# A change to a kernel

A Trainium2 kernel in raw Bass. Each change is traced through the code before it is run; then its result is given, and at the end why.

## The inputs

From the reference program:

~~~python
D_MODEL = 1024
BATCH = 1
SEQ = 512
DEPTH = 1
HEAD_DIM = 64
FOX_HEADS = 8
SWA_Q_HEADS = 8
SWA_KV_HEADS = 2
SWA_GROUP = SWA_Q_HEADS // SWA_KV_HEADS
WINDOW = 128
Q_BLOCK = 128
ROPE_THETA = 10000.0
D_FF = -(-8 * D_MODEL // (3 * 256)) * 256
DEEPNORM_ALPHA = (2 * DEPTH) ** 0.25
DEEPNORM_BETA = (8 * DEPTH) ** -0.25
LN_EPS = 1e-5
FOX_W = FOX_HEADS * HEAD_DIM
SWA_QW = SWA_Q_HEADS * HEAD_DIM
SWA_KVW = SWA_KV_HEADS * HEAD_DIM
IN_COLS = 3 * FOX_W + FOX_HEADS + SWA_QW + 2 * SWA_KVW + 2 * D_MODEL
kernel_name = "fox_swa_sink_gated_hybrid_deepnorm"
_drawn_inputs = setup_inputs
def setup_inputs(seed: int = 0) -> dict:
    key = jax.random.key(seed)
    ks = jax.random.split(key, 16)
    L = DEPTH
    nrm = jax.random.normal
    x = nrm(ks[0], (BATCH, SEQ, D_MODEL), jnp.float32)
    col_scale = jnp.concatenate([
        jnp.ones((2 * FOX_W,), jnp.float32),
        jnp.full((FOX_W,), DEEPNORM_BETA, jnp.float32),
        jnp.ones((FOX_HEADS + SWA_QW + SWA_KVW,), jnp.float32),
        jnp.full((SWA_KVW,), DEEPNORM_BETA, jnp.float32),
        jnp.ones((2 * D_MODEL,), jnp.float32)])
    w_in = nrm(ks[1], (L, D_MODEL, IN_COLS), jnp.float32) * (D_MODEL ** -0.5) * col_scale
    b_forget = 1.0 + 0.1 * nrm(ks[2], (L, FOX_HEADS), jnp.float32)
    attn_sinks = 0.5 * nrm(ks[3], (L, SWA_Q_HEADS), jnp.float32)
    w_o_fox = nrm(ks[4], (L, FOX_W, D_MODEL), jnp.float32) * (FOX_W ** -0.5)
    w_o_swa = nrm(ks[5], (L, SWA_QW, D_MODEL), jnp.float32) * (SWA_QW ** -0.5)
    w_out = nrm(ks[6], (L, D_MODEL, D_MODEL), jnp.float32) * (D_MODEL ** -0.5) * DEEPNORM_BETA
    ln1_g = 1.0 + 0.02 * nrm(ks[7], (L, D_MODEL), jnp.float32)
    ln1_b = 0.02 * nrm(ks[8], (L, D_MODEL), jnp.float32)
    w_gate = nrm(ks[9], (L, D_MODEL, D_FF), jnp.float32) * (D_MODEL ** -0.5)
    w_up = nrm(ks[10], (L, D_MODEL, D_FF), jnp.float32) * (D_MODEL ** -0.5)
    w_down = nrm(ks[11], (L, D_FF, D_MODEL), jnp.float32) * (D_FF ** -0.5) * DEEPNORM_BETA
    ln2_g = 1.0 + 0.02 * nrm(ks[12], (L, D_MODEL), jnp.float32)
    ln2_b = 0.02 * nrm(ks[13], (L, D_MODEL), jnp.float32)
    return {"x": x, "w_in": w_in, "b_forget": b_forget, "attn_sinks": attn_sinks,
            "w_o_fox": w_o_fox, "w_o_swa": w_o_swa, "w_out": w_out,
            "ln1_g": ln1_g, "ln1_b": ln1_b, "w_gate": w_gate, "w_up": w_up,
            "w_down": w_down, "ln2_g": ln2_g, "ln2_b": ln2_b}
def setup_inputs(seed=0):
    import zlib
    import numpy as np
    out = dict(_drawn_inputs(seed))
    spreads = {}
    factors = {'b_forget': 64.0,
     'attn_sinks': 31.676,
     'ln1_g': 2.756,
     'ln1_b': 2.87,
     'ln2_g': 8.362,
     'ln2_b': 7.942}
    for name, (base, spread) in spreads.items():
        noise = np.random.default_rng([zlib.crc32(name.encode()), seed]).standard_normal(out[name].shape)
        drawn = base * np.exp(spread * noise) if base else spread * noise
        out[name] = __import__('jax').numpy.asarray(drawn.astype(out[name].dtype))
    for name, factor in factors.items():
        out[name] = (out[name] * factor).astype(out[name].dtype)
    return out
~~~

## The kernel

This version passes the check below. Parts that the changes do not touch are left out, as marked.

~~~python
from contextlib import ExitStack
import numpy as np
import concourse.bass as bass
from concourse import mybir
ALU = mybir.AluOpType
ACT = mybir.ActivationFunctionType
F32 = mybir.dt.float32
F32R = mybir.dt.float32r
BF16 = mybir.dt.bfloat16
AX_X = mybir.AxisListType.X
P = 128
SEQ = 512
D = 1024
D_FF = 2816
HD = 64
HEADS = 8
FOX_W = HEADS * HD
# ... lines 18 to 22 left out
TB = SEQ // P
KC = D // P
FT = D_FF // P
N_KS = 0
N_QS = (1, 2, 4, 5)
N_VF = 3
N_QF = 6
N_KF = 10
N_V = 14
N_G = 18
N_WO = 34
N_WOUT = 42
N_FF = 50
N_DN = N_FF + 2 * FT
SLABS = N_DN + FT
VF_W = KV_W + HEADS
FIRST = 4
RAW = 2
SPL = 4
# ... lines 42 to 59 stand in the diff
    return [a for a in range(UNITS) if unit_step(a) + stage == n]
def proj_bank(n):
    if n in ROPE_SLABS:
        return ROPE_BANKS[ROPE_SLABS.index(n)]
    if n < N_V:
        return 0 if n % 2 else 7
    return 1 if n >= 30 and n % 2 == 0 else 0
def score_regions(a):
    if a < 8:
        return [(2, 0, 128, 0, 0), (2, 128, 256, 0, 128), (3, 0, 256, 1, 384), (3, 256, 256, 2, 640)]
    return [(2, 0, 128, 0, 0), (3, 0, 256, 0, 128), (2, 128, 384, 0, 384), (4, 0, 512, 0, 768)]
def key_regions(a):
    if a < 8:
        return [(0, 256), (256, 256), (512, 256), (768, 128)]
    return [(0, 512), (512, 384), (1024, 256), (896, 128)]
def pt_parts(a):
    return [(5, 512), (6, 384)] if a < 8 else [(5, 512), (6, 512), (7, 256)]
def probT_parts_before(a):
# ... lines 78 to 83 left out
def program(nc, xT, x, slabs, vf_slab, rope, sel, b_forget, sinks, ln1_g, ln1_b, ln2_g, ln2_b, out):
    ctx = ExitStack()
    with ctx:
        base = -(-nc.sbuf_base // 64) * 64
        def at(name, kb, shape, dt=F32):
            return nc.alloc_sbuf_tensor_at(name, shape, dt, offset=base + int(kb * 1024))
# ... lines 90 to 99 left out
        x_raw = at("x_raw", 32, [P, KC, SEQ])
        q_s = at("q_s", 32, [P, HEADS, SEQ], F32R)
        kh_s = at("kh_s", 48, [P, 2, SEQ], F32R)
        kl_s = at("kl_s", 52, [P, SEQ], F32R)
        v_s = at("v_s", 54, [P, TB, 2, 2 * HD], F32R)
        rope1 = [at("rope1_even", 58, [P, SEQ]), at("rope1_odd", 146, [P, SEQ])]
        rope2 = at("rope2", 60, [P, SEQ])
        rope3 = at("rope3", 62, [P, SEQ])
        gates = at("gates", 32, [P, KC, 2, SEQ])
        hTh = at("hTh", 32, [P, KC, SEQ], F32R)
        hTl = at("hTl", 48, [P, KC, SEQ], F32R)
        kh_f = at("kh_f", 64, [P, HEADS, SEQ], F32R)
        kl_f = at("kl_f", 80, [P, 4, SEQ], F32R)
        q_f = at("q_f", 88, [P, HEADS, SEQ], F32R)
        v_f = at("v_f", 104, [P, TB, HEADS, 2 * HD], F32R)
        o_f = at("o_f", 88, [P, 4, 2, SEQ], F32R)
        o_s = at("o_s", 120, [P, 4, 2, SEQ], F32R)
        res = at("res", 64, [P, TB, D])
# ... lines 118 to 126 stand in the diff
        mt1 = at("mt1", 136, [P, SEQ])
        mt2 = at("mt2", 138, [P, SEQ])
        mg = at("mg", 140, [P, 2, SEQ])
        raw = at("raw", 151, [P, RAW * D])
        sh = at("sh", 159, [P, SPL * D + 64], F32R)
        sl = at("sl", 175.25, [P, SPL * D + 64], F32R)
# ... lines 133 to 138 stand in the diff
        mask_b = at("mask_b", 200.25, [P, 2 * P], BF16)
        o_low = at("o_low", 200.75, [P, SEQ])
        o_sum = at("o_sum", 202.75, [P, SEQ])
        sel_sb = at("sel_sb", 204.75, [32, HEADS])
        bf_sb = at("bf_sb", 204.8125, [P, HEADS])
        sink_sb = at("sink_sb", 204.875, [P, HEADS])
        fg = at("fg", 205, [P, 10, TB * HEADS])
        c_hi = at("c_hi", 206.25, [P, TB * HEADS], F32R)
        nmax = at("nmax", 206.375, [P, 2, 4])
        smax = at("smax", 206.4375, [P, 2, 4])
        den = at("den", 206.5, [P, 2, 4])
        esink = at("esink", 206.5625, [P, 2, 4])
        rden = at("rden", 206.625, [P, 2, 4])
        stats = at("stats", 206.6875, [P, 2, 12])
        mv = at("mv", 206.8125, [P, 2, 2])
        rstd = at("rstd", 206.84375, [P, 2, 4])
        eps_sb = at("eps_sb", 206.90625, [P, 1])
        warm = at("warm", 206.9375, [P, 1])
        ps = ctx.enter_context(nc.psum_tensor("ps", [P, 8, 512], F32))
# ... lines 158 to 165 left out
        res_landed = sem("res_landed")
        ln2_landed = sem("ln2_landed")
        consts_made = sem("consts_made")
# ... lines 169 to 171 left out
        lo_ready = sem("lo_ready")
# ... lines 173 to 181 left out
        qk_taken = sem("qk_taken")
# ... lines 183 to 189 left out
        bias_ready = sem("bias_ready")
# ... lines 191 to 201 left out
        pv_done = sem("pv_done")
        o_low_done = sem("o_low_done")
        o_sum_done = sem("o_sum_done")
        o_hi = sem("o_hi")
# ... lines 206 to 240 left out
        def width_of(n):
            return KC * VF_W if n == N_VF else D
        block = ctx.enter_context(nc.Block())
        @block.sync
        def _(sp):
            def load(n):
                if n < FIRST:
                    src = vf_slab if n == N_VF else slabs[n]
# ... lines 249 to 261 left out
            with sp.Fori(0, (SLABS - FIRST - RAW) // RAW) as i:
                for r in range(RAW):
                    n = FIRST + RAW + r
                    sp.wait_ge(lo_ready, i * RAW + (n - RAW + 1))
# ... lines 266 to 268 left out
            for t in range(TB):
                for half in range(2):
                    sp.wait_ge((ln_left, ln_right)[half], TB + t + 1)
                    cols = slice(512 * half, 512 * half + 512)
                    sp.dma_start(out[t * P:(t + 1) * P, cols], res[:, t, cols]).then_inc(out_landed, 16)
            sp.wait_ge(out_landed, 16 * 2 * TB)
        @block.gpsimd
        def _(pool):
            pool.memset(ident[:, :], 0.0).then_inc(consts_made, 1)
            pool.memset(ones[:, :], 1.0).then_inc(consts_made, 1)
            pool.memset(mask_b[:, :], 0.0).then_inc(consts_made, 1)
            pool.memset(stack[:, :, :], 1.0).then_inc(consts_made, 1)
            pool.wait_ge(consts_made, 4)
            pool.affine_select(out=ident[:, :], in_=ident[:, :], compare_op=ALU.not_equal, fill=1.0,
                               base=0, pattern=[[-1, P]], channel_multiplier=1).then_inc(consts_made, 1)
            pool.affine_select(out=tri[:, :], in_=ones[:, :], compare_op=ALU.is_ge, fill=0.0,
                               base=0, pattern=[[1, P]], channel_multiplier=-1).then_inc(consts_made, 1)
            pool.affine_select(out=mask_b[:, 0:P], in_=mask_b[:, 0:P], compare_op=ALU.is_gt, fill=NEG,
                               base=0, pattern=[[1, P]], channel_multiplier=-1).then_inc(consts_made, 1)
            pool.affine_select(out=mask_b[:, P:2 * P], in_=mask_b[:, P:2 * P], compare_op=ALU.is_ge, fill=NEG,
                               base=0, pattern=[[-1, P]], channel_multiplier=1).then_inc(consts_made, 1)
            pool.wait_ge(consts_made, 8)
            pool.tensor_copy(ident_b[:, :], ident[:, :]).then_inc(consts_made, 1)
            pool.memset(eps_sb[:, :], LN_EPS).then_inc(consts_made, 1)
            pool.wait_ge(x_landed[KC - 1], 16)
            pool.dma_start(sel_sb[:, :], sel).then_inc(small_landed, 16)
            pool.dma_start(bf_sb[:, :], b_forget.partition_broadcast(P)).then_inc(small_landed, 16)
            pool.dma_start(sink_sb[:, :], sinks.partition_broadcast(P)).then_inc(small_landed, 16)
            for k in range(len(ROPE_SLABS)):
                pool.wait_ge(rope_rot, k + 1)
                if k == 0:
                    pool.wait_ge(cs_landed, 16)
# ... lines 301 to 315 stand in the diff
                if k >= 2:
                    pool.wait_ge(ln_left, k - 1)
                pool.tensor_scalar(v, mv[:, k % 2, 1:2], LN_EPS, -0.5, ALU.add, ALU.mult).then_inc(ln_newton, 1)
                pool.wait_ge(ln_rec, k + 1)
                pool.wait_ge(ln_newton, 2 * k + 1)
                pool.tensor_scalar(y, r, v, r, ALU.mult, ALU.mult).then_inc(ln_newton, 1)
                pool.wait_ge(ln_newton, 2 * k + 2)
                pool.tensor_scalar(y, y, 1.5, r, ALU.add, ALU.mult).then_inc(ln_rstd, 1)
            def right_half(k):
                r = res[:, k % TB, D // 2:D]
                b = (ln1p, ln2p)[k // TB][:, 1, D // 2:D]
                pool.wait_ge(ln_scaled, k + 1)
                pool.tensor_tensor(r, r, b, ALU.add).then_inc(ln_right, 1)
            for k in range(TB):
                reciprocal_root(k)
                if k == 0:
                    pool.wait_ge(res_landed, 48)
# ... lines 333 to 339 stand in the diff
            for k in range(TB, 2 * TB):
                reciprocal_root(k)
                if k == TB:
                    pool.wait_ge(ln2_landed, 32)
                if k != LAST_LN:
                    right_half(k)
        @block.scalar
        def _(act):
            def slab_hi(n):
                if n < FIRST:
                    act.wait_ge(first_landed[n], 16)
                else:
                    act.wait_ge(slab_landed[n % RAW], landed_count(n))
                    act.wait_ge(slab_done, n - SPL + 1)
                act.activation(slot(sh, n, width_of(n)), raw_of(n), ACT.Copy).then_inc(hi_ready, 1)
            def rope_rotate(n, k):
                b = proj_bank(n)
                act.wait_ge(slab_done, n + 1)
# ... lines 358 to 366 left out
            def rope_split(n, k):
                act.wait_ge(rope_sum, k + 1)
                if n == N_KS:
                    for g in range(2):
                        for dst in range(2):
                            last = act.activation(kh_s[half(dst), g, :], rope1[k % 2][half(g), :], ACT.Copy)
# ... lines 373 to 377 left out
            def take(n):
                b = proj_bank(n)
                if n == N_VF:
# ... lines 381 to 388 left out
                elif N_QF <= n < N_KF:
                    act.wait_ge(slab_done, n + 1)
                    for g in range(2):
                        last = act.activation(q_f[half(g), 2 * (n - N_QF) + g, :], ps[half(g), b, :], ACT.Copy,
                                              scale=SCALE)
                    last.then_inc(qk_hi, 1)
                elif N_KF <= n < N_V:
                    act.wait_ge(slab_done, n + 1)
                    for g in range(2):
                        for dst in range(2):
                            last = act.activation(kh_f[half(dst), 2 * (n - N_KF) + g, :], ps[half(g), b, :], ACT.Copy)
# ... lines 400 to 409 left out
            def exps(a):
# ... lines 411 to 416 left out
                if a < 8:
                    j, g = unit_place(a)
                    h = j + 4 * g
                    act.activation(esink[:, b, :], nmax[:, b, :], ACT.Exp, bias=sink_sb[:, h:h + 1])
                for i, (bank, col, w, _, off) in enumerate(score_regions(a)):
                    last = act.activation(prob[:, off:off + w], ps[:, bank, col:col + w], ACT.Exp,
                                          bias=nmax[:, b, i:i + 1], accum_out=den[:, b, i:i + 1])
                last.then_inc(exp_done, 1)
            def take_probT(a):
                act.wait_ge(probT_done, a + 1)
                if a >= 1:
                    act.wait_ge(pv_done, a)
                for k, (bank, w) in enumerate(pt_parts(a)):
                    act.activation(pth[:, 512 * k:512 * k + w], ps[:, bank, 0:w], ACT.Copy).then_inc(probT_hi, 1)
            def take_o_low(a):
                j, g = unit_place(a)
                act.wait_ge(pv_done, a + 1)
# ... lines 434 to 441 left out
            def rstd_root(k):
                act.wait_ge(ln_var, k + 1)
                if k == 0:
                    act.wait_ge(consts_made, 10)
                act.activation(rstd[:, k % 2, 1:2], mv[:, k % 2, 1:2], ACT.Sqrt, bias=eps_sb[:, :]).then_inc(ln_root, 1)
            def scale_right(k):
                r = res[:, k % TB, D // 2:D]
                act.wait_ge(ln_centred, k + 1)
                act.wait_ge(ln_rstd, k + 1)
                act.activation(r, r, ACT.Copy, scale=rstd[:, k % 2, 3:4]).then_inc(ln_scaled, 1)
            def h_hi(t):
                act.wait_ge(hT_done, t + 1)
                for half in range(2):
                    src = ps[:, WOUT_BANKS[t][half], :].rearrange("p (c q) -> p c q", c=4)
                    act.activation(hTh[:, 4 * half:4 * half + 4, t * P:(t + 1) * P], src, ACT.Copy)\
                        .then_inc(hT_hi, 1)
            def part_of_slab_hi(n, q):
                act.wait_ge(part_landed[2 * n + q], 16)
                act.activation(slot(sh, n)[:, PART[q]], raw_of(n)[:, PART[q]], ACT.Copy)\
                    .then_inc(hi_ready if q else part_hi, 1)
            for c in range(KC):
                act.wait_ge(x_landed[c], 16)
                act.activation(xh[:, c, :], x_raw[:, c, :], ACT.Copy).then_inc(x_hi, 1)
                if c < 2:
                    part_of_slab_hi(0, c)
            for q in range(2):
# ... lines 468 to 473 stand in the diff
                take(n - 1)
                for a in units_at(n, 2):
                    take_o_low(a)
                for a in units_at(n, 1):
                    take_probT(a)
                for a in units_at(n, 0):
                    exps(a)
                if n == N_QF:
                    rope_rotate(n - 1, len(ROPE_SLABS) - 1)
                for a in units_at(n, 2):
                    take_o(a)
                if N_WO <= n < N_WOUT:
                    m = n - N_WO
# ... lines 487 to 499 stand in the diff
                    m = n - 1 - N_WO
                    act.wait_ge(merge_sum, m + 1)
                    act.activation(mh[:, m, :], mg[:, m % 2, :], ACT.Copy).then_inc(merge_hi, 1)
            for k in range(2):
                rstd_root(k)
                scale_right(k)
            h_hi(0)
            rstd_root(2)
            slab_hi(N_FF)
            scale_right(2)
            slab_hi(N_FF + 1)
            h_hi(1)
            h_hi(2)
            slab_hi(N_FF + 2)
            rstd_root(3)
            scale_right(3)
            slab_hi(N_FF + 3)
            h_hi(3)
            def silu(f):
                act.wait_ge(slab_done, N_FF + 2 * f + 1)
                act.activation(sg[:, f % 2, :], ps[:, FF_BANKS[f % 2][0], :], ACT.Silu).then_inc(silu_done, 1)
            for r in range(4):
                if r % 2:
                    silu(r // 2)
                slab_hi(N_FF + r + 4)
# ... lines 525 to 527 left out
            with act.Fori(1, FT // 2) as i:
                for r in range(4):
                    m = N_FF + r + AHEAD + 1
                    if r % 2:
                        fi = r // 2
                        act.wait_ge(slab_done, i * 4 + (N_FF + r))
# ... lines 534 to 538 left out
            def down_step(i, r, slab, split):
                m = N_DN + r + AHEAD + 1
                if split:
                    act.wait_ge(slab_done, i * 4 + (N_DN + r - 1))
                    act.wait_ge(ff_done, i * 4 + (r + 3))
                    s = (r + 2) % SPL
                    act.activation(ah[:, s:s + 1, :], ffT[:, bass.ds(i * 4 + (r + 2), 1), :], ACT.Copy)\
                        .then_inc(a_hi, 1)
                if slab:
                    act.wait_ge(slab_landed[m % RAW], i * (16 * 4 // RAW) + landed_count(m))
                    act.wait_ge(slab_done, i * 4 + (m - SPL + 1))
                    act.activation(slot(sh, m), raw_of(m), ACT.Copy).then_inc(hi_ready, 1)
            with act.Fori(0, 4) as i:
                for r in range(4):
                    down_step(i, r, True, True)
            for r in range(4):
                down_step(4, r, 16 + r + AHEAD + 1 < FT, 16 + r + 2 < FT)
            for t in range(TB):
                rstd_root(TB + t)
                if TB + t != LAST_LN:
                    scale_right(TB + t)
        @block.vector
# ... lines 561 to 566 stand in the diff
            def low(dst, src, hi):
                return dve.tensor_tensor(dst, src, hi.bitcast(F32), ALU.subtract)
            def rope_cosine(n, k):
                dve.wait_ge(slab_done, n + 1)
                if k == 0:
                    dve.wait_ge(cs_landed, 16)
                if k >= 2:
                    dve.wait_ge(rope_done, k - 1)
                dve.scalar_tensor_tensor(out=rope1[k % 2][:, :], in0=ps[:, proj_bank(n), :],
                                         scalar=1.0 if n == N_KS else SCALE, in1=cs[:, 0, :],
                                         op0=ALU.mult, op1=ALU.mult).then_inc(rope_cos, 1)
            def rope_add(k):
                dve.wait_ge(rope_sin, k + 1)
                dve.wait_ge(rope_cos, k + 1)
                dve.tensor_tensor(rope1[k % 2][:, :], rope1[k % 2][:, :], rope3[:, :], ALU.add).then_inc(rope_sum, 1)
            def rope_low(n, k):
                dve.wait_ge(rope_sum, k + 1)
                dve.wait_ge(rope_hi, k + 1)
# ... lines 585 to 591 left out
            def take(n):
                b = proj_bank(n)
                if n == N_VF:
# ... lines 595 to 601 left out
                elif N_QF <= n < N_KF:
                    dve.wait_ge(qk_hi, n - N_QF + 1)
                    for g in range(2):
                        h = 2 * (n - N_QF) + g
                        last = dve.scalar_tensor_tensor(
                            out=q_f[half(1 - g), h, :], in0=ps[half(g), b, :], scalar=SCALE,
                            in1=q_f[half(g), h, :].bitcast(F32), op0=ALU.mult, op1=ALU.subtract)
                    last.then_inc(qk_taken, 1)
                elif N_KF <= n < N_V:
                    dve.wait_ge(qk_hi, n - N_QF + 1)
                    for g in range(2):
                        last = low(kl_f[half(g), n - N_KF, :], ps[half(g), b, :], kh_f[half(g), 2 * (n - N_KF) + g, :])
                    last.then_inc(qk_taken, 1)
                elif n == N_G - 1:
                    for t in range(TB):
                        dve.wait_ge(v_hi, t + 2)
                        low(v_f[:, t, :, HD:2 * HD], ps[:, V_BANKS[t], :].rearrange("p (h d) -> p h d", d=HD),
                            v_f[:, t, :, 0:HD]).then_inc(v_taken, 1)
            fgn = [0]
            def fg_step(ins):
# ... lines 622 to 638 stand in the diff
                fg_step(dve.tensor_tensor(d, e, um, ALU.subtract))
                fg_step(dve.reciprocal(ru, u))
                fg_step(dve.tensor_tensor(d, d, ru, ALU.mult))
                fg_step(dve.tensor_scalar(mn, z, 0.0, None, ALU.min))
                fg_step(dve.tensor_tensor(mn, mn, d, ALU.subtract))
                dve.wait_ge(fg_act, 2)
                fg_step(dve.tensor_tensor(lf, mn, lnu, ALU.subtract))
# ... lines 646 to 652 stand in the diff
                th = lambda ap: ap.rearrange("p (t h) -> p t h", t=TB)
                fg_step(dve.tensor_scalar(stack[:, :, 0:8], th(c_hi[:, :].bitcast(F32)), -1.0, None, ALU.mult))
                fg_step(dve.tensor_scalar(stack[:, :, 8:16], th(c_lo), -1.0, None, ALU.mult))
                fg_step(dve.tensor_copy(stack[:, :, 48:56], th(c_hi[:, :].bitcast(F32))))
# ... lines 657 to 664 stand in the diff
                    dve.wait_ge(scores_done, 8 + h - 1)
                dve.tensor_scalar(bias_l[:, h % 2, :], bias_l32[:, :], sel_sb[:, h:h + 1], None, ALU.mult)\
                    .then_inc(bias_l_ready, 1)
            def maxima(a):
                b = a % 2
                dve.wait_ge(scores_done, a + 1)
                if a >= 2:
                    dve.wait_ge(exp_done, a - 1)
                j, g = unit_place(a)
                for i, (bank, col, w, _, _) in enumerate(score_regions(a)):
                    s = ps[:, bank, col:col + w]
                    if a < 8:
                        dve.tensor_reduce(smax[:, b, i:i + 1], s, AX_X, ALU.max).then_inc(max_part, 1)
                    else:
                        last = dve.tensor_reduce(nmax[:, b, i:i + 1], s, AX_X, ALU.max, negate=True)
                if a < 8:
                    h = j + 4 * g
                    dve.wait_ge(max_part, 4 * (a + 1))
                    last = dve.tensor_scalar(nmax[:, b, :], smax[:, b, :], sink_sb[:, h:h + 1], -1.0,
                                             ALU.max, ALU.mult)
                last.then_inc(max_done, 1)
            def normalise(a):
                b = a % 2
                dve.wait_ge(exp_done, a + 1)
                if a < 8:
                    dve.tensor_tensor(den[:, b, :], den[:, b, :], esink[:, b, :], ALU.add).then_inc(den_part, 1)
# ... lines 691 to 702 left out
            def sum_o(a):
# ... lines 704 to 707 left out
                dve.tensor_tensor(o_sum[half(g), :], ps[half(0), O_BANK, :], o_low[half(g), :], ALU.add)\
                    .then_inc(o_sum_done, 1)
            def take_o(a):
                j, g = unit_place(a)
                dst = o_s if a < 8 else o_f
                dve.wait_ge(o_hi, a + 1)
                dve.wait_ge(o_sum_done, a + 1)
                low(dst[half(g), j, 1, :], o_sum[half(g), :], dst[half(g), j, 0, :]).then_inc(o_lo, 1)
            def merge(m):
# ... lines 717 to 727 left out
                dve.tensor_tensor(mg[:, m % 2, :], mt1[:, :], mt2[:, :], ALU.add).then_inc(merge_sum, 1)
# ... lines 729 to 737 left out
            def layer_norm(k):
                ln, t, s = k // TB, k % TB, k % 2
                banks = (WOUT_BANKS, DN_BANKS)[ln][t]
                params = (ln1p, ln2p)[ln]
                cols = [slice(512 * q, 512 * q + 512) for q in range(2)]
                if k == 0:
                    dve.wait_ge(res_landed, 48)
# ... lines 745 to 749 left out
                def residual(q):
                    if k == TB - 1:
                        dve.wait_ge(slab_done, N_FF)
                    else:
                        dve.wait_ge(block_done, 2 * (k - (k >= TB)) + q + 1)
                    r = res[:, t, cols[q]]
                    return signal(dve.scalar_tensor_tensor(out=r, in0=r, scalar=ALPHA, in1=ps[:, banks[q], :],
                                                           op0=ALU.mult, op1=ALU.add))
                def statistics(q, after):
                    dve.wait_ge(ln_part, after)
                    return signal(dve.bn_stats(stats[:, s, 6 * q:6 * q + 6], res[:, t, cols[q]]))
# ... lines 761 to 773 left out
                def centre(q):
                    r = res[:, t, cols[q]]
# ... lines 776 to 783 left out
                for q in range(2 if k == LAST_LN else 1):
                    r = res[:, t, cols[q]]
                    if q:
                        dve.wait_ge(ln_centred, k + 1)
                    dve.scalar_tensor_tensor(out=r, in0=r, scalar=rstd[:, s, 3:4], in1=params[:, 1, cols[q]],
                                             op0=ALU.mult, op1=ALU.add).then_inc(ln_right if q else ln_left, 1)
            def h_lo(t):
                tok = slice(t * P, (t + 1) * P)
                for q in range(2):
                    dve.wait_ge(hT_hi, 2 * t + q + 1)
                    src = ps[:, WOUT_BANKS[t][q], :].rearrange("p (c q) -> p c q", c=4)
                    last = low(hTl[:, 4 * q:4 * q + 4, tok], src, hTh[:, 4 * q:4 * q + 4, tok])
                last.then_inc(hT_ready, 1)
            def part_of_slab_lo(n, q):
                dve.wait_ge(hi_ready if q else part_hi, n + 1)
                low(slot(sl, n)[:, PART[q]], raw_of(n)[:, PART[q]], slot(sh, n)[:, PART[q]])\
                    .then_inc(lo_ready if q else part_lo, 1)
            for c in range(KC):
                dve.wait_ge(x_hi, c + 1)
                dve.tensor_tensor(xl[:, c, :], x_raw[:, c, :], xh[:, c, :].bitcast(F32), ALU.subtract)\
                    .then_inc(x_lo, 1)
                if c < 2:
                    part_of_slab_lo(0, c)
            for q in range(2):
                part_of_slab_lo(1, q)
# ... lines 809 to 827 stand in the diff
                    bias_stacks()
                if n == N_CUM + 1:
                    take_stacks()
                for a in units_at(n + 1, 0):
                    if a >= 8:
                        head_bias(a - 8)
                for a in units_at(n, 0):
                    normalise(a)
                for a in units_at(n, 2):
                    take_o(a)
                if N_WO < n <= N_WOUT:
# ... lines 839 to 847 stand in the diff
                layer_norm(t)
# ... lines 849 to 855 stand in the diff
                dve.wait_ge(silu_done, f + 1)
                dve.wait_ge(slab_done, N_FF + 2 * f + 2)
                dve.tensor_tensor(ffT[:, f, :], sg[:, f, :], ps[:, FF_BANKS[f][1], :], ALU.mult).then_inc(ff_done, 1)
            for r in range(4):
                if r % 2:
                    hidden(r // 2)
                slab_lo(N_FF + r + 4)
            for k in range(2):
                dve.wait_ge(a_hi, k + 1)
                low(al[:, k, :], ffT[:, k, :], ah[:, k, :]).then_inc(a_lo, 1)
            with dve.Fori(1, FT // 2) as i:
                for r in range(4):
                    m = N_FF + r + AHEAD + 1
                    if r % 2:
                        fi = r // 2
                        dve.wait_ge(silu_done, i * 2 + (fi + 1))
                        dve.wait_ge(slab_done, i * 4 + (N_FF + r + 1))
                        dve.tensor_tensor(ffT[:, bass.ds(i * 2 + fi, 1), :], sg[:, fi:fi + 1, :],
# ... lines 874 to 876 left out
                    low(slot(sl, m), raw_of(m), slot(sh, m)).then_inc(lo_ready, 1)
            def down_step(i, r, slab, split):
                m = N_DN + r + AHEAD + 1
# ... lines 880 to 884 left out
                if slab:
                    dve.wait_ge(hi_ready, i * 4 + (m + 1))
                    low(slot(sl, m), raw_of(m), slot(sh, m)).then_inc(lo_ready, 1)
# ... lines 888 to 890 left out
            for r in range(4):
                down_step(4, r, 16 + r + AHEAD + 1 < FT, 16 + r + 2 < FT)
# ... lines 893 to 895 left out
        def _(pe):
            def mm3(dst, lh, ll, rh, rl, start, stop):
                pe.matmul(dst, lh, rh, start=start, stop=False)
                pe.matmul(dst, ll, rh, start=False, stop=False)
                return pe.matmul(dst, lh, rl, start=False, stop=stop)
# ... lines 901 to 903 left out
            def scores(a):
# ... lines 905 to 909 left out
                if a == 0:
                    pe.wait_ge(vs_taken, 1)
                    pe.wait_ge(consts_made, 9)
                elif a == 8:
                    pe.wait_ge(v_taken, TB)
                    pe.wait_ge(qk_taken, 8)
# ... lines 916 to 922 left out
                for i, (bank, col, w, k0, _) in enumerate(regions):
                    pe.matmul(ps[:, bank, col:col + w], q[:, i * P:(i + 1) * P], kh[:, k0 * P:k0 * P + w],
                              start=bank not in seen, stop=False, skip_group_check=True)
                    seen.add(bank)
# ... lines 927 to 929 left out
                if a >= 8:
                    for i, (bank, col, w, _, _) in enumerate(regions):
                        pe.matmul(ps[:, bank, col:col + w], bias_l[:, a % 2, i * P:(i + 1) * P], bias_r[:, 0:w],
# ... lines 933 to 938 left out
            def transposes(a):
# ... lines 940 to 945 left out
                for i, (_, _, w, _, off) in enumerate(score_regions(a)):
                    k0 = i + 1 - w // P
                    for kb in range(k0, i + 1):
                        col = keys[kb][0] + (i - kb) * P
                        last = pe.transpose(ps[:, 5 + col // 512, col % 512:col % 512 + P],
                                            prob[:, off + (kb - k0) * P:off + (kb - k0 + 1) * P], ident[:, :])
                last.then_inc(probT_done, 1)
            def values(a):
                _, g = unit_place(a)
                pe.wait_ge(probT_taken, a + 1)
                if a == 0:
                    pe.wait_ge(rope_rot, 5)
                if a >= 1:
                    pe.wait_ge(o_sum_done, a)
                for kb, (col, w) in enumerate(key_regions(a)):
                    v = v_s[:, kb, g, :] if a < 8 else v_f[:, kb, a - 8, :]
                    for part in (pth, ptl):
                        last = pe.matmul(ps[:, O_BANK, kb * P:kb * P + w], v, part[:, col:col + w],
                                         start=(kb == 0 and part is pth), stop=(kb == TB - 1 and part is ptl),
                                         skip_group_check=True)
# ... lines 966 to 975 stand in the diff
                last.then_inc(cum_done, 1)
# ... lines 977 to 983 stand in the diff
                    pe.wait_ge(rope_rot, n - 5)
                elif 8 <= n < N_V:
# ... lines 986 to 995 stand in the diff
                    pe.wait_ge(o_sum_done, UNITS)
                elif n < N_WO and n > 30:
                    pe.wait_ge(gate_taken, n - N_G - 1)
                elif n in (N_WO, N_WO + 1):
                    pe.wait_ge(exp_done, UNITS)
                    pe.wait_ge(probT_taken, UNITS)
                elif N_WO + 2 <= n < N_WOUT:
                    pe.wait_ge(merge_taken, n - N_WO - 1)
            def slab(n, between):
                if n >= 2:
                    pe.wait_ge(lo_ready, n + 1)
                bank_free(n)
                b = proj_bank(n)
                if n == N_VF:
                    for t in range(TB):
                        dst = ps[:, 2 + t // 2, (t % 2) * VF_W:(t % 2 + 1) * VF_W]
                        for c in range(KC):
                            tok = slice(t * P, (t + 1) * P)
                            last = mm3(dst, xh[:, c, tok], xl[:, c, tok], *cut(n, c * VF_W, (c + 1) * VF_W),
                                       start=(c == 0), stop=(c == KC - 1))
                elif N_V <= n < N_G:
                    for t in range(TB):
                        if t == 1:
                            between()
                        for i in range(2):
                            c = 2 * (n - N_V) + i
# ... lines 1022 to 1024 left out
                elif n < N_WO:
                    for c in range(KC):
                        if n < 2 and c == 0:
                            pe.wait_ge(part_lo, n + 1)
                        if n < 2 and c == KC // 2:
                            pe.wait_ge(lo_ready, n + 1)
# ... lines 1031 to 1036 left out
                else:
                    pe.wait_ge(o_lo, UNITS)
# ... lines 1039 to 1048 left out
            def turn(n):
                for a in units_at(n, 1):
                    transposes(a)
            for n in range(N_WOUT):
                for a in units_at(n, 0):
                    scores(a)
                for a in units_at(n, 2):
                    values(a)
                if n == N_CUM:
                    cumulative()
                if n == N_CUM + 1:
# ... lines 1060 to 1079 left out
            for c in range(KC - WOUT_TAIL):
                n = N_WOUT + c
                pe.wait_ge(lo_ready, n + 1)
# ... lines 1083 to 1091 left out
            def turn_h(t):
                pe.wait_ge(ln_left, t + 1)
                pe.wait_ge(ln_right, t + 1)
                for c in range(KC):
                    last = pe.transpose(ps[:, WOUT_BANKS[t][c // 4], (c % 4) * P:(c % 4 + 1) * P],
                                        res[:, t, c * P:(c + 1) * P], ident[:, :])
                last.then_inc(hT_done, 1)
            def wait_wout(c):
                pe.wait_ge(lo_ready, N_WOUT + c + 1)
# ... lines 1101 to 1115 left out
            for r in range(4):
                pe.wait_ge(lo_ready, N_FF + r + 1)
                ff_slab(N_FF + r, r // 2, r % 2, slice(0, 2 * P), False)
# ... lines 1119 to 1121 left out
            for r in range(4):
                ff_slab(N_FF + r, r // 2, r % 2, slice(2 * P, SEQ), True)
            with pe.Fori(1, FT // 2) as i:
                for r in range(4):
                    n = N_FF + r
                    pe.wait_ge(lo_ready, i * 4 + (n + 1))
# ... lines 1128 to 1133 left out
            def down(i, r, peel):
                n = N_DN + r
                pe.wait_ge(lo_ready, i * 4 + (n + 1))
# ... lines 1137 to 1150 left out
            def wait_down(c):
                pe.wait_ge(lo_ready, N_DN + c + 1)
                pe.wait_ge(a_lo, c + 1)
            by_blocks(N_DN, FT - DN_TAIL, DN_TAIL, hidden, DN_BANKS, wait_down, lambda t, c: None, False)
def rope_table():
# ... lines 1156 to 1159 left out
    return np.ascontiguousarray(np.stack([np.concatenate([cos] * 4), np.concatenate([-sin, sin] * 2)], axis=1))
def head_selector():
    return (np.arange(32)[:, None] % HEADS == np.arange(HEADS)[None, :]).astype(np.float32)
def lay_out_slabs(w_in, w_o_fox, w_o_swa, w_out, w_gate, w_up, w_down):
    cols = np.cumsum([FOX_W, FOX_W, FOX_W, HEADS, FOX_W, KV_W, KV_W, D, D])
# ... lines 1165 to 1172 left out
    gates = np.stack([by_columns(gf), by_columns(gs)], axis=1).reshape(16, P, D)
    wo = by_columns(np.concatenate([w_o_fox, os_]))
    ff = np.stack([by_columns(w_gate), by_columns(w_up)], axis=1).reshape(2 * FT, P, D)
# ... lines 1176 to 1179 left out
def kernel(**inputs):
# ... lines 1181 to 1184 left out
    arrays = {
# ... lines 1186 to 1193 left out
        "ln1_g": np.ascontiguousarray(a["ln1_g"][0]),
        "ln1_b": np.ascontiguousarray(a["ln1_b"][0]),
# ... lines 1196 to 1205 left out
~~~

## The check

Each version is built for the chip and then run in the instruction-level simulator with its race detector on. The run must end, and the outputs must be finite and agree with the reference within bounds. A version can fail by a data race, a semaphore race, a deadlock, NaN or inf, wrong values, a read of memory that it has not written, or a refusal by the build. The simulator fills memory that was never written with NaN and refuses most reads of bytes that still belong to an earlier tile.

## Change 1, to the kernel above

~~~diff
--- before.py
+++ after.py
@@ -42,18 +42,19 @@
 AHEAD = SPL - 1
 PART = (slice(0, D // 2), slice(D // 2, D))
 LAST_LN = 2 * TB - 1
-N_CUM = 10
+N_CUM = 16
 WOUT_TAIL = 4
 DN_TAIL = 4
 ROPE_SLABS = (N_KS, *N_QS)
 ROPE_BANKS = (7, 0, 6, 5, 1)
-POOL_LO = (N_FF, N_FF + 1, N_FF + 2)
+POOL_LO = (*range(10, 17), *range(N_FF, N_FF + 3))
 UNITS = 16
 V_BANKS = (2, 3, 4, 7)
 WOUT_BANKS = ((6, 7), (0, 1), (2, 3), (4, 5))
 DN_BANKS = ((2, 3), (4, 5), (6, 7), (0, 1))
 FF_BANKS = ((6, 7), (0, 1))
 O_BANK = 1
+C_BANK = 0
 def unit_step(a):
     return 6 + a if a < 8 else 19 + a - 8
 def units_at(n, stage):
@@ -118,9 +119,6 @@
         ln1p = at("ln1p", 80, [P, 2, D])
         ffT = at("ffT", 88, [P, FT, SEQ])
         first_raw = at("first_raw", 104, [P, FIRST, KC * VF_W])
-        tri = at("tri", 132, [P, P])
-        ones = at("ones", 132.5, [P, P])
-        stack = at("stack", 133, [P, TB, 64])
         prob = at("prob", 136, [P, 1280])
         pth = at("pth", 141, [P, 1280], F32R)
         ptl = at("ptl", 146, [P, 1280], F32R)
@@ -133,6 +131,9 @@
         cs = at("cs", 191.5, [P, 2, SEQ])
         bias_r = at("bias_r", 191.5, [32, SEQ], F32R)
         bias_l32 = at("bias_l32", 193.5, [32, SEQ])
+        tri = at("tri", 195.5, [P, P])
+        ones = at("ones", 196, [P, P])
+        stack = at("stack", 196.5, [P, TB, 64])
         bias_l = at("bias_l", 195.5, [32, 2, SEQ], F32R)
         ident = at("ident", 199.5, [P, P])
         ident_b = at("ident_b", 200, [P, P], BF16)
@@ -301,15 +302,18 @@
                 else:
                     pool.wait_ge(rope_sum, k)
                 pool.tensor_tensor(rope3[:, :], rope2[:, :], cs[:, 1, :], ALU.mult).then_inc(rope_sin, 1)
-            pool.wait_ge(pv_done, UNITS)
-            pool.dma_start(res[:, :, :], x.rearrange("(t p) d -> p t d", p=P)).then_inc(res_landed, 16)
-            pool.dma_start(ln1p[:, 0, :], ln1_g.partition_broadcast(P)).then_inc(res_landed, 16)
-            pool.dma_start(ln1p[:, 1, :], ln1_b.partition_broadcast(P)).then_inc(res_landed, 16)
             def slab_lo(n):
                 pool.wait_ge(hi_ready, n + 1)
                 pool.wait_ge(lo_ready, n)
                 pool.tensor_tensor(slot(sl, n), raw_of(n), slot(sh, n).bitcast(F32), ALU.subtract)\
                     .then_inc(lo_ready, 1)
+            for n in POOL_LO:
+                if n < N_FF:
+                    slab_lo(n)
+            pool.wait_ge(pv_done, UNITS)
+            pool.dma_start(res[:, :, :], x.rearrange("(t p) d -> p t d", p=P)).then_inc(res_landed, 16)
+            pool.dma_start(ln1p[:, 0, :], ln1_g.partition_broadcast(P)).then_inc(res_landed, 16)
+            pool.dma_start(ln1p[:, 1, :], ln1_b.partition_broadcast(P)).then_inc(res_landed, 16)
             def reciprocal_root(k):
                 v, _, r, y = (rstd[:, k % 2, q:q + 1] for q in range(4))
                 pool.wait_ge(ln_var, k + 1)
@@ -333,7 +337,8 @@
                 right_half(k)
                 if k == TB - 2:
                     for n in POOL_LO:
-                        slab_lo(n)
+                        if n >= N_FF:
+                            slab_lo(n)
             pool.wait_ge(slab_done, N_FF)
             pool.dma_start(ln2p[:, 0, :], ln2_g.partition_broadcast(P)).then_inc(ln2_landed, 16)
             pool.dma_start(ln2p[:, 1, :], ln2_b.partition_broadcast(P)).then_inc(ln2_landed, 16)
@@ -468,6 +473,10 @@
                 part_of_slab_hi(1, q)
             for n in range(2, AHEAD + 1):
                 slab_hi(n)
+            def exp_table():
+                act.activation(warm[:, :], eps_sb[:, :], ACT.Exp)
+            act.wait_ge(consts_made, 10)
+            exp_table()
             for n in range(1, N_WOUT + KC - WOUT_TAIL + 1):
                 if n - 1 in ROPE_SLABS and n < N_QF:
                     rope_rotate(n - 1, ROPE_SLABS.index(n - 1))
@@ -487,13 +496,12 @@
                     act.wait_ge(gate_taken, 2 * m + 2)
                     act.activation(gates[:, m, :, :], gates[:, m, :, :], ACT.Sigmoid).then_inc(gate_sig, 1)
                 slab_hi(n + AHEAD)
-                if n == N_VF + 1:
+                if n == N_V:
                     act.wait_ge(fg_dve, 3)
                     act.activation(fg[:, 2, :], fg[:, 1, :], ACT.Exp, scale=-1.0).then_inc(fg_act, 1)
                     act.wait_ge(fg_dve, 4)
                     act.activation(fg[:, 4, :], fg[:, 3, :], ACT.Ln).then_inc(fg_act, 1)
-                    act.wait_ge(consts_made, 10)
-                    act.activation(warm[:, :], eps_sb[:, :], ACT.Exp)
+                    exp_table()
                 if n - 1 in ROPE_SLABS:
                     rope_split(n - 1, ROPE_SLABS.index(n - 1))
                 if N_WO < n <= N_WOUT:
@@ -561,6 +569,8 @@
         def _(dve):
             def slab_lo(n):
                 dve.wait_ge(hi_ready, n + 1)
+                if n - 1 in POOL_LO:
+                    dve.wait_ge(lo_ready, n)
                 w = width_of(n)
                 dve.tensor_tensor(slot(sl, n, w), raw_of(n), slot(sh, n, w).bitcast(F32),
                                   ALU.subtract).then_inc(lo_ready, 1)
@@ -622,17 +632,16 @@
                 fgn[0] += 1
                 ins.then_inc(fg_dve, 1)
                 dve.wait_ge(fg_dve, fgn[0])
-            def forget_gate_1():
-                z, az, e, u, lnu = (fg[:, k, :] for k in range(5))
+            def forget_logits():
                 dve.wait_ge(slab_done, N_VF + 1)
                 dve.wait_ge(small_landed, 48)
                 logit = ps[:, 2:4, 0:2 * VF_W].rearrange("p a (b c) -> p a b c", b=2)[:, :, :, KV_W:VF_W]
                 bf = bf_sb[:, :].unsqueeze(1).unsqueeze(1).broadcast_to([P, 2, 2, HEADS])
-                fg_step(dve.tensor_tensor(z.rearrange("p (a b h) -> p a b h", a=2, b=2), logit, bf, ALU.add))
+                fg_step(dve.tensor_tensor(fg[:, 0, :].rearrange("p (a b h) -> p a b h", a=2, b=2), logit, bf, ALU.add))
+            def forget_gate():
+                z, az, e, u, lnu, um, d, ru, mn, lf = (fg[:, k, :] for k in range(10))
                 fg_step(dve.tensor_scalar(az, z, -1.0, None, ALU.mult))
                 fg_step(dve.tensor_tensor(az, z, az, ALU.max))
-            def forget_gate_2():
-                z, az, e, u, lnu, um, d, ru, mn, lf = (fg[:, k, :] for k in range(10))
                 dve.wait_ge(fg_act, 1)
                 fg_step(dve.tensor_scalar(u, e, 1.0, None, ALU.add))
                 fg_step(dve.tensor_scalar(um, u, -1.0, None, ALU.add))
@@ -646,7 +655,7 @@
             def bias_stacks():
                 dve.wait_ge(cum_done, 1)
                 c_sb, c_lo = fg[:, 0, :], fg[:, 1, :]
-                fg_step(dve.tensor_copy(c_sb, ps[:, 4, 0:TB * HEADS]))
+                fg_step(dve.tensor_copy(c_sb, ps[:, C_BANK, 0:TB * HEADS]))
                 fg_step(dve.tensor_copy(c_hi[:, :], c_sb))
                 fg_step(dve.tensor_tensor(c_lo, c_sb, c_hi[:, :].bitcast(F32), ALU.subtract))
                 dve.wait_ge(consts_made, 4)
@@ -657,8 +666,8 @@
                 fg_step(dve.tensor_copy(stack[:, :, 56:64], th(c_lo)))
             def take_stacks():
                 dve.wait_ge(stackT_done, 1)
-                dve.tensor_copy(bias_r[:, :], ps[0:32, 4, :]).then_inc(bias_ready, 1)
-                dve.tensor_copy(bias_l32[:, :], ps[32:64, 4, :]).then_inc(bias_ready, 1)
+                dve.tensor_copy(bias_r[:, :], ps[0:32, C_BANK, :]).then_inc(bias_ready, 1)
+                dve.tensor_copy(bias_l32[:, :], ps[32:64, C_BANK, :]).then_inc(bias_ready, 1)
             def head_bias(h):
                 dve.wait_ge(bias_ready, 2)
                 if h >= 2:
@@ -809,19 +818,17 @@
             for n in range(2, AHEAD + 1):
                 slab_lo(n)
             for n in range(1, N_WOUT + KC - WOUT_TAIL + 1):
-                if n - 1 in ROPE_SLABS and n < N_QF:
+                for a in units_at(n, 0):
+                    maxima(a)
+                if n - 1 in ROPE_SLABS:
                     rope_cosine(n - 1, ROPE_SLABS.index(n - 1))
                 if n - 2 in ROPE_SLABS:
                     rope_low(n - 2, ROPE_SLABS.index(n - 2))
                 if n == N_VF + 1:
-                    forget_gate_1()
+                    forget_logits()
                 take(n - 1)
                 for a in units_at(n, 2):
                     sum_o(a)
-                for a in units_at(n, 0):
-                    maxima(a)
-                if n == N_QF:
-                    rope_cosine(n - 1, len(ROPE_SLABS) - 1)
                 for a in units_at(n, 1):
                     take_probT(a)
                 if n == N_CUM:
@@ -839,9 +846,10 @@
                     merge(n - 1 - N_WO)
                 if n - 1 in ROPE_SLABS:
                     rope_add(ROPE_SLABS.index(n - 1))
-                slab_lo(n + AHEAD)
-                if n == N_VF + 1:
-                    forget_gate_2()
+                if n + AHEAD not in POOL_LO:
+                    slab_lo(n + AHEAD)
+                if n == N_V:
+                    forget_gate()
                 if N_WO < n <= N_WOUT:
                     merge_low(n - 1 - N_WO)
             for t in range(3):
@@ -849,7 +857,6 @@
             for t in range(3):
                 h_lo(t)
             layer_norm(3)
-            dve.wait_ge(lo_ready, N_FF + 3)
             slab_lo(N_FF + 3)
             h_lo(3)
             def hidden(f):
@@ -966,10 +973,10 @@
                 last.then_inc(pv_done, 1)
             def cumulative():
                 pe.wait_ge(fg_dve, 11)
-                pe.wait_ge(consts_made, 9)
+                pe.wait_ge(qk_taken, 8)
                 lf = fg[:, 9, :]
                 for t in range(TB):
-                    dst = ps[:, 4, t * HEADS:(t + 1) * HEADS]
+                    dst = ps[:, C_BANK, t * HEADS:(t + 1) * HEADS]
                     for s in range(t):
                         pe.matmul(dst, ones[:, :], lf[:, s * HEADS:(s + 1) * HEADS], start=(s == 0), stop=False)
                     last = pe.matmul(dst, tri[:, :], lf[:, t * HEADS:(t + 1) * HEADS], start=(t == 0), stop=True)
@@ -977,7 +984,7 @@
             def stacks():
                 pe.wait_ge(fg_dve, 18)
                 for t in range(TB):
-                    last = pe.transpose(ps[0:64, 4, t * P:(t + 1) * P], stack[:, t, :], ident[:, :])
+                    last = pe.transpose(ps[0:64, C_BANK, t * P:(t + 1) * P], stack[:, t, :], ident[:, :])
                 last.then_inc(stackT_done, 1)
             def bank_free(n):
                 if n in (6, 7):
@@ -986,10 +993,9 @@
                     pe.wait_ge(qk_taken, n - 7)
                 elif n == N_V:
                     pe.wait_ge(exp_done, 8)
-                    pe.wait_ge(bias_ready, 2)
                     pe.wait_ge(qk_taken, 7)
                 elif n == N_G:
-                    pe.wait_ge(qk_taken, 8)
+                    pe.wait_ge(bias_ready, 2)
                 elif N_G < n < 30:
                     pe.wait_ge(gate_taken, n - N_G)
                 elif n == 30:
~~~

### Trace

1. Hunks, in order.
- Constants: `N_CUM` 10 to 16; `POOL_LO` gains 10..16; `C_BANK = 0`.
- `tri`, `ones`, `stack` move to 195.5, 196, 196.5 KiB, inside `bias_l`.
- Pool: `slab_lo(10..16)` after the rope loop, before the `pv_done` wait; the later loop keeps 50..52.
- ACT: early `exp_table()`; the gate's Exp/Ln pair moves from n = 4 to n = 14.
- DVE `slab_lo`: waits `lo_ready >= n` when n−1 is in `POOL_LO`.
- DVE: `forget_logits` at n = 4, `forget_gate` at n = 14.
- `bias_stacks`, `take_stacks`: bank 4 to bank 0.
- DVE loop: `maxima` first, `rope_cosine` for all rope slabs early, pool slabs skipped.
- Explicit `lo_ready` wait before `slab_lo(53)` removed.
- PE: `cumulative` waits `qk_taken >= 8` instead of `consts_made >= 9`; `cumulative`, `stacks` use bank 0; the `bias_ready` wait moves from n = 14 to n = 18, replacing `qk_taken >= 8`.

2. `lo_ready` counts. DVE makes slabs up to 9 (at n = 6), pool 10..16, DVE 17 at n = 14. Can the two engines' increments interleave? Pool's slab 10 waits `lo_ready >= 10`, which needs DVE's slab 9. DVE's slab 17 has 16 in `POOL_LO` and waits `lo_ready >= 17`. Slab 53 has 52 in `POOL_LO` and waits 53, equal to the removed line. Slot reuse of `sl` is carried by `hi_ready`, since ACT's `slab_hi` waits `slab_done >= n - SPL + 1`. The increments form one chain.

3. Does pool reach slab 10 in time? Its last rope step (k = 4) waits `rope_rot >= 5` (ACT at n = 6) and `rope_sum >= 4` (DVE at n = 5). ACT at n = 6 runs `exps(0)` first, needing `scores(0)` and `maxima(0)`, none of which needs `lo_ready` above 10. PE needs `lo_ready >= 11` only at slab 10. ACT's `slab_hi(12)` at n = 9 needs the raw reload, which waits `lo_ready >= 11`; that needs `hi_ready >= 11` from ACT n = 7. Slab 16 needs `slab_hi(16)` at ACT n = 13 and `slab_done >= 13`. Each edge points backwards, so no cycle.

4. Gate handshake at n = 14. `fg_dve`: 1 from `forget_logits`, 2 and 3 from the `az` steps, `u` is 4, `um` 5, then d 6, ru 7, d 8, mn 9, mn 10, lf 11. ACT waits 3 and 4, PE waits 11; `bias_stacks` adds seven for 18. The constants agree. DVE's `slab_lo(17)` precedes `forget_gate` and needs `hi_ready >= 18`; ACT issues `slab_hi(17)` before its `fg_dve >= 3` wait. `slab_hi(17)` needs `slab_done >= 14` and a landing behind `lo_ready >= 16`, both reachable without the gate. `fg[:, 0]` holds z from n = 4 to 14 with no other writer, as `bias_stacks` now runs at n = 16.

5. Bank 0 writers. `proj_bank`: slabs 7, 9, 11, 13 use 0; slabs 14..17 write `V_BANKS` (2, 3, 4, 7); slab 18 uses 0 (18 < 30). Is slab 13's bank drained before `cumulative` at n = 16? `take(13)` on DVE gives `qk_taken` = 8 (slabs 6..13), after `qk_hi >= 8` covers ACT's read. `cumulative` waits exactly 8. Its four groups run one after another; each `start` clears bits, not data, as the Trainium skill's "PSUM — Partial Sum Buffer" states, so earlier column blocks survive. For t = 3: ones, ones, ones, tri, with `start` only at s = 0. `stacks` at n = 17 waits `fg_dve >= 18`, past the read at step 12. Slab 18 waits `bias_ready >= 2`, after both copies out of bank 0. No unit is live between n = 15 and 19 on scores (`unit_step(8)` = 19), and `O_BANK` is 1.

6. Removed waits. `consts_made >= 9` in `cumulative`: PE already waited for it in `scores(0)` at n = 6. `qk_taken >= 8` at n = 18: already waited at n = 16. `bias_ready` at n = 14 guarded bank 4, which nothing now uses before V; unit scores for a < 8 use banks 2 and 3, covered by `exp_done >= 8`. `scores(8)` at n = 19 follows the n = 18 wait, so `bias_r` is ready.

7. New SBUF overlap. `tri` 195.5–196, `ones` 196–196.5, `stack` 4·64·4 = 1024 bytes, 196.5–197.5; `cs` ends at 195.5. `bias_l` spans 195.5–199.5 on partitions 0–31, with slot 0 over all three. First write: `head_bias(0)` at DVE n = 18 (`units_at(19, 0)`), after `bias_ready >= 2`. That follows `take_stacks`, which waited `stackT_done`, incremented by the last transpose. The Trainium skill's "TensorE: Matmul & The Clock Gate" states that matmuls start and end in program order, so the `tri`, `ones` and `stack` reads are finished. Nothing reads the three names later. Their first writes are pool's memsets (for `tri`, its `affine_select`) at the start. `bias_r` and `bias_l32` overwrite `cs` at n = 17, long after the last rope reads; DVE's `rope_add(4)` waited `rope_sin >= 5`. Transposing into `ps[0:64, 0, ...]` differs only in bank.

8. Reordered DVE work. At n = 6 the order is `maxima(0)`, `rope_cosine(5, 4)`, `rope_low(4, 3)`, `take(5)` (no printed branch). `maxima(0)` needs `scores(0)`, which needs `vs_taken` (n = 4) and the low part of head 0's q from slab 1 (n = 3); the per-unit waits of `scores` are left out. If unit 0 used slab 4's rope, the earlier order would have hidden it; `unit_place` is left out, but with `h = j + 4 * g` and four q slabs, j = 0 is slab 1. `rope_cosine(5, 4)` reads bank 1 after `slab_done >= 6` and waits `rope_done >= 3`, from `rope_low` k = 2 at DVE n = 4. It writes `rope1[0]`, apart from `rope1[1]` that `rope_low(4, 3)` reads. ACT's `rope_rotate(5, 4)` also reads bank 1; its further waits are left out, and it still comes later in ACT's n = 6. If it waits `rope_cos`, an earlier cosine only helps.

9. `maxima(a)` ahead of `take(n-1)` and `sum_o`. At n = 8: `maxima(2)` needs `scores(2)`, first in PE's n = 8, after slab 7 (wait `rope_rot >= 2`). At n = 10: slab 9 waits `qk_taken >= 2`, given by `take(7)` at DVE n = 8. `values(1)` at PE n = 9 needs `o_sum_done >= 1`, from DVE n = 8. At n = 19: `scores(8)` needs `v_taken >= 4` and `head_bias(0)`, both DVE n = 18. At n = 26: `scores(15)` needs `head_bias(7)` from n = 25. `smax`/`nmax` slot b is guarded by `exp_done >= a - 1`; unit a−2's `normalise` uses `den`, `esink`. All producers lie in earlier trips.

10. `exp_table` writes `warm` twice on ACT, at the start and at n = 14. Is that write-after-write ordered? Between them, ACT's later instructions increment `hi_ready`, and ACT waits on `slab_done`, which derives from those increments. The first write is ordered after `consts_made >= 10`, covering `eps_sb`. Pool's operands `raw`, `sh`, `sl` are all SBUF, with width D for slabs 10..16.

11. Weighing. No step found a cycle, an unordered access or a stale read. The riskiest new access is `head_bias(0)` overwriting `tri`, `ones` and `stack`, closed by `dve.wait_ge(bias_ready, 2)` behind `stackT_done`; next is bank 0 at slab 18, closed by `pe.wait_ge(bias_ready, 2)`. The omitted waits of `scores` and `rope_rotate` leave some doubt. The version is expected to pass.

Verdict before the run: it passes the check (chance of passing: 72 in 100).

### Result

The version passed the check.

## Why change 1 passed

A near version failed with a data race:

~~~text
RaceCondition: Single-core race (core 0)
WRITE(o_s_74) without proper synchronization with prior op READ(tri_79) which is PE instruction #673, but this WRITE is only synchronized with PE instructions through #648.
Prior Instruction I-3010 :  PE Matmult wait:S[qk_taken]>=8 out=[dt.float32@ps_set:[[4096, 128], [1, 8]]] in=[dt.float32@fg_103_set+288:[[320, 128], [1, 8]], dt.float32@tri_79_set:[[128, 128], [1, 128]]] start_tensor_calc=True stop_tensor_calc=True tile_size=(128, 128) tile_position=(0, 0) 
[cut]
~~~

From that version to this one:

~~~diff
--- before.py
+++ after.py
@@ -120,7 +120,4 @@
         ffT = at("ffT", 88, [P, FT, SEQ])
         first_raw = at("first_raw", 104, [P, FIRST, KC * VF_W])
-        tri = at("tri", 132, [P, P])
-        ones = at("ones", 132.5, [P, P])
-        stack = at("stack", 133, [P, TB, 64])
         prob = at("prob", 136, [P, 1280])
         pth = at("pth", 141, [P, 1280], F32R)
@@ -135,4 +132,7 @@
         bias_r = at("bias_r", 191.5, [32, SEQ], F32R)
         bias_l32 = at("bias_l32", 193.5, [32, SEQ])
+        tri = at("tri", 195.5, [P, P])
+        ones = at("ones", 196, [P, P])
+        stack = at("stack", 196.5, [P, TB, 64])
         bias_l = at("bias_l", 195.5, [32, 2, SEQ], F32R)
         ident = at("ident", 199.5, [P, P])
~~~

The riskiest place is the later read of the constants. `N_CUM = 16` moves `cumulative` and `stacks` from steps 10 and 11 to steps 16 and 17, after the steps at which `take_o` writes the last units of `o_s`. From the code, `o_s` at 120 KiB holds 4·2·512·4 = 16384 bytes, so it spans 120 to 136 KiB and covers the old `tri` (132), `ones` (132.5) and `stack` (133). Index j = 3 of `o_s` begins at 132 KiB, and `take_o` writes units 0 to 7 at steps 8 to 15.

The near version kept those addresses. Its message names `WRITE(o_s_74)` against `READ(tri_79)` in I-3010, the first `cumulative` matmul (`wait:S[qk_taken]>=8`, PE #673), with the write ordered only through #648. The writer is likely ACT's `take_o` for a j = 3 unit. On a chip `tri` would likely be overwritten before use (not run).

The rule comes from the code and the message: tensors placed by `at` can share bytes, so a later name's write must be ordered after the earlier name's last read of the same bytes. With `N_CUM = 10` the read came earlier in PE's order, likely before `values` of those units.

The three moved `at` lines put the constants under `bias_l` (195.5 to 199.5 KiB). Its first write is `head_bias(0)`, behind `dve.wait_ge(bias_ready, 2)`, which follows `stackT_done`.

The trace in hindsight. Step 7 decided it: the new addresses sit under `bias_l`, and DVE's wait on `stackT_done` in `take_stacks`, ahead of `head_bias(0)`, orders the overwrite. It did not note the overlap with `o_s` that made the move necessary. 

Step 8 rested on left-out lines: `unit_place`, the waits of `scores` and `rope_rotate`, and where `rope_done` is incremented. Step 3 used the left-out waits of `exps` and `scores` and the left-out DMA lines of the reload; step 9 used the left-out waits of `scores`. The run settles those doubts, and the `warm` double write of step 10, for the simulator only.

To carry over. When a change delays the last read of a hand-placed SBUF tensor, recompute in bytes which other `at` tensors overlap it. Check that their later writes to the shared bytes still wait on something after that read.
